# Final RMSNorm output path: gain applied from a broadcast row on VectorE after plain PE transposes, with single-engine evacuation and fewer start-up loads

A Trainium2 kernel in raw Bass, reviewed for correctness before it was run.

## The reference

~~~python
import math
import jax, jax.numpy as jnp
from jax import lax
import numpy as np
D_MODEL = 1024
BATCH = 1
SEQ = 512
DEPTH = 2
DEC_BATCH = 8
DEC_SEQ = 8
PAST_LEN = 4096
PAGE_SIZE = 128
D_MIX = D_MODEL
D_HALF = D_MIX // 2
LRU_HEADS = 8
LRU_HEAD_DIM = D_HALF // LRU_HEADS
LRU_CONV = 4
RG_C = 8.0
SC_CONV = 3
FFN_CONV = 3
D_FF = 2816
N_IN = 5 * D_HALF
EPS = 1e-6
kernel_name = "hybrid_rglru_shortconv_convffn_step"
def rmsnorm(x, g):
    xf = x.astype(jnp.float32)
    y = xf * lax.rsqrt(jnp.mean(xf * xf, axis=-1, keepdims=True) + EPS)
    return (y * g.astype(jnp.float32)).astype(x.dtype)
def causal_conv(x, buf, w):
    K = w.shape[0]
    T = x.shape[1]
    xp = jnp.concatenate([buf.astype(x.dtype), x], axis=1)
    y = xp[:, 0:T] * w[0]
    for k in range(1, K):
        y = y + xp[:, k:k + T] * w[k]
    return y, xp[:, T:]
def block_diag(x, w, b):
    B_, T_, _ = x.shape
    xh = x.reshape(B_, T_, LRU_HEADS, LRU_HEAD_DIM)
    y = jnp.einsum('bthi,hij->bthj', xh, w).reshape(B_, T_, D_HALF)
    return y + b
def rglru(x, r, i, lam, h0):
    xf = x.astype(jnp.float32)
    rf = r.astype(jnp.float32)
    if_ = i.astype(jnp.float32)
    log_a = -RG_C * rf * jax.nn.softplus(-lam.astype(jnp.float32))
    a = jnp.exp(log_a)
    mult = jnp.sqrt(-jnp.expm1(2.0 * log_a))
    b = mult * (if_ * xf)
    b = b.at[:, 0].add(a[:, 0] * h0.astype(jnp.float32))
    def comb(left, right):
        a1, b1 = left
        a2, b2 = right
        return a1 * a2, a2 * b1 + b2
    _, h = lax.associative_scan(comb, (a, b), axis=1)
    return h.astype(x.dtype), h[:, -1].astype(h0.dtype)
def layer(x, c, st_h, st_lc, st_sc, st_fc,
          w_ada, b_ada, norm1_g, norm2_g, w_in, lru_conv_w, lru_conv_b,
          lru_wa, lru_ba, lru_wx, lru_bx, lru_lambda, sc_conv_w, w_out,
          ffn_w_up, ffn_conv_w, ffn_w_down):
    mod = (jax.nn.silu(c) @ w_ada + b_ada)[:, None, :]
    sh1, sc1, g1, sh2, sc2, g2 = jnp.split(mod, 6, axis=-1)
    hn = rmsnorm(x, norm1_g) * (1.0 + sc1) + sh1
    proj = hn @ w_in
    xl, gl, bs, cs, hs = jnp.split(proj, 5, axis=-1)
    xc, new_lc = causal_conv(xl, st_lc, lru_conv_w)
    xc = xc + lru_conv_b
    r = jax.nn.sigmoid(block_diag(xc, lru_wa, lru_ba))
    ig = jax.nn.sigmoid(block_diag(xc, lru_wx, lru_bx))
    h_seq, h_last = rglru(xc, r, ig, lru_lambda, st_h)
    lru_out = h_seq * jax.nn.gelu(gl)
    zc, new_sc = causal_conv(cs * hs, st_sc, sc_conv_w)
    sc_out = bs * zc
    mix = jnp.concatenate([lru_out, sc_out], axis=-1) @ w_out
    x = x + g1 * mix
    hn2 = rmsnorm(x, norm2_g) * (1.0 + sc2) + sh2
    u, v = jnp.split(hn2 @ ffn_w_up, 2, axis=-1)
    uc, new_fc = causal_conv(u, st_fc, ffn_conv_w)
    x = x + g2 * ((jax.nn.gelu(uc) * v) @ ffn_w_down)
    return x, h_last, new_lc, new_sc, new_fc
def run_trunk(x, c, st_h, st_lc, st_sc, st_fc, w_ada, b_ada, norm1_g, norm2_g,
              w_in, lru_conv_w, lru_conv_b, lru_wa, lru_ba, lru_wx, lru_bx,
              lru_lambda, sc_conv_w, w_out, ffn_w_up, ffn_conv_w, ffn_w_down,
              final_g):
    hs, lcs, scs, fcs = [], [], [], []
    for l in range(DEPTH):
        x, h, lc, sc, fc = layer(
            x, c, st_h[l], st_lc[l], st_sc[l], st_fc[l],
            w_ada[l], b_ada[l], norm1_g[l], norm2_g[l], w_in[l], lru_conv_w[l],
            lru_conv_b[l], lru_wa[l], lru_ba[l], lru_wx[l], lru_bx[l],
            lru_lambda[l], sc_conv_w[l], w_out[l], ffn_w_up[l], ffn_conv_w[l],
            ffn_w_down[l])
        hs.append(h); lcs.append(lc); scs.append(sc); fcs.append(fc)
    y = rmsnorm(x, final_g)
    return y, jnp.stack(hs), jnp.stack(lcs), jnp.stack(scs), jnp.stack(fcs)
def setup_inputs(seed: int = 0) -> dict:
    key = jax.random.key(seed)
    ks = iter(jax.random.split(key, 40))
    nrm = lambda shape, s: jax.random.normal(next(ks), shape, jnp.float32) * s
    d = {}
    d["x_prompt"] = nrm((BATCH, SEQ, D_MODEL), 1.0)
    d["x_sample"] = nrm((DEC_BATCH, DEC_SEQ, D_MODEL), 1.0)
    d["c_prompt"] = nrm((BATCH, D_MODEL), 1.0)
    d["c_sample"] = nrm((DEC_BATCH, D_MODEL), 1.0)
    d["state_lru_h"] = nrm((DEPTH, DEC_BATCH, D_HALF), 0.5)
    d["state_lru_conv"] = nrm((DEPTH, DEC_BATCH, LRU_CONV - 1, D_HALF), 0.5)
    d["state_sc_conv"] = nrm((DEPTH, DEC_BATCH, SC_CONV - 1, D_HALF), 0.5)
    d["state_ffn_conv"] = nrm((DEPTH, DEC_BATCH, FFN_CONV - 1, D_FF), 0.5)
    d["w_ada"] = nrm((DEPTH, D_MODEL, 6 * D_MODEL), 0.5 * D_MODEL ** -0.5)
    d["b_ada"] = nrm((DEPTH, 6 * D_MODEL), 0.01)
    d["norm1_g"] = 1.0 + nrm((DEPTH, D_MODEL), 0.01)
    d["norm2_g"] = 1.0 + nrm((DEPTH, D_MODEL), 0.01)
    d["w_in"] = nrm((DEPTH, D_MODEL, N_IN), D_MODEL ** -0.5)
    d["lru_conv_w"] = nrm((DEPTH, LRU_CONV, D_HALF), LRU_CONV ** -0.5)
    d["lru_conv_b"] = nrm((DEPTH, D_HALF), 0.01)
    d["lru_wa"] = nrm((DEPTH, LRU_HEADS, LRU_HEAD_DIM, LRU_HEAD_DIM), LRU_HEAD_DIM ** -0.5)
    d["lru_ba"] = nrm((DEPTH, D_HALF), 0.01)
    d["lru_wx"] = nrm((DEPTH, LRU_HEADS, LRU_HEAD_DIM, LRU_HEAD_DIM), LRU_HEAD_DIM ** -0.5)
    d["lru_bx"] = nrm((DEPTH, D_HALF), 0.01)
    u = jax.random.uniform(next(ks), (DEPTH, D_HALF), jnp.float32, 0.9, 0.999)
    a0 = u ** (1.0 / RG_C)
    d["lru_lambda"] = jnp.log(a0) - jnp.log1p(-a0)
    d["sc_conv_w"] = nrm((DEPTH, SC_CONV, D_HALF), SC_CONV ** -0.5)
    d["w_out"] = nrm((DEPTH, D_MIX, D_MODEL), D_MIX ** -0.5)
    d["ffn_w_up"] = nrm((DEPTH, D_MODEL, 2 * D_FF), D_MODEL ** -0.5)
    d["ffn_conv_w"] = nrm((DEPTH, FFN_CONV, D_FF), FFN_CONV ** -0.5)
    d["ffn_w_down"] = nrm((DEPTH, D_FF, D_MODEL), D_FF ** -0.5)
    d["final_g"] = 1.0 + nrm((D_MODEL,), 0.01)
    return d
def reference(x_prompt, x_sample, c_prompt, c_sample, state_lru_h, state_lru_conv,
              state_sc_conv, state_ffn_conv, w_ada, b_ada, norm1_g, norm2_g, w_in,
              lru_conv_w, lru_conv_b, lru_wa, lru_ba, lru_wx, lru_bx, lru_lambda,
              sc_conv_w, w_out, ffn_w_up, ffn_conv_w, ffn_w_down, final_g):
    dt = x_prompt.dtype
    p_h = jnp.zeros((DEPTH, BATCH, D_HALF), dt)
    p_lc = jnp.zeros((DEPTH, BATCH, LRU_CONV - 1, D_HALF), dt)
    p_sc = jnp.zeros((DEPTH, BATCH, SC_CONV - 1, D_HALF), dt)
    p_fc = jnp.zeros((DEPTH, BATCH, FFN_CONV - 1, D_FF), dt)
    y_prompt, nh_p, nlc_p, nsc_p, nfc_p = run_trunk(
        x_prompt, c_prompt, p_h, p_lc, p_sc, p_fc, w_ada, b_ada, norm1_g, norm2_g,
        w_in, lru_conv_w, lru_conv_b, lru_wa, lru_ba, lru_wx, lru_bx, lru_lambda,
        sc_conv_w, w_out, ffn_w_up, ffn_conv_w, ffn_w_down, final_g)
    y_sample, nh_s, nlc_s, nsc_s, nfc_s = run_trunk(
        x_sample, c_sample, state_lru_h, state_lru_conv, state_sc_conv,
        state_ffn_conv, w_ada, b_ada, norm1_g, norm2_g, w_in, lru_conv_w,
        lru_conv_b, lru_wa, lru_ba, lru_wx, lru_bx, lru_lambda, sc_conv_w, w_out,
        ffn_w_up, ffn_conv_w, ffn_w_down, final_g)
    return (y_prompt, y_sample, nh_p, nlc_p, nsc_p, nfc_p, nh_s, nlc_s, nsc_s, nfc_s)
_drawn_inputs = setup_inputs
def setup_inputs(seed=0):
    import zlib
    import numpy as np
    out = dict(_drawn_inputs(seed))
    spreads = {}
    factors = {'norm1_g': 3.772,
     'norm2_g': 26.719,
     'lru_ba': 43.319,
     'lru_bx': 30.467,
     'final_g': 31.062,
     'lru_conv_b': 4.554}
    for name, (base, spread) in spreads.items():
        noise = np.random.default_rng([zlib.crc32(name.encode()), seed]).standard_normal(out[name].shape)
        drawn = base * np.exp(spread * noise) if base else spread * noise
        out[name] = __import__('jax').numpy.asarray(drawn.astype(out[name].dtype))
    for name, factor in factors.items():
        out[name] = (out[name] * factor).astype(out[name].dtype)
    return out
~~~

## The kernel before

This version passed the check below.

Parts that the change does not touch are left out, as marked.

~~~python
from contextlib import ExitStack
import concourse.bass as bass
from concourse import mybir
F32 = mybir.dt.float32
F32R = mybir.dt.float32r
ALU = mybir.AluOpType
ACT = mybir.ActivationFunctionType
P = 128
EPS = 1e-6
RG_C = 8.0
def hybrid_trunk_kernel(nc, a, o):
    L, D = a["w_ada"].shape[:2]
    SEQ = a["x_prompt"].shape[1]
    NB, TS = a["x_sample"].shape[:2]
    DH = a["lru_lambda"].shape[1]
    DFF = a["ffn_conv_w"].shape[2]
    HD = a["lru_wa"].shape[2]
    KX, KH, KF = D // P, DH // P, DFF // P
    HALF = (SEQ + NB * TS) // 2
    HP, HB = SEQ // 2, NB // 2
    HS = HALF - HP
    TOK = 2 * HALF
    PADS = 3
    SB0, SW = PADS + SEQ, PADS + TS
    PADW = SB0 + NB * SW
    NJ = 1 + NB
    GROUPS = [8, 8, KF - 16]
    NST_ = NB * TS
    assert (KX, KH, KF, HALF, NJ) == (8, 4, 22, 288, 9)
    V_BADA, V_N1, V_N2, V_CW, V_CB, V_BA, V_BX, V_LAM, V_SW = 0, 48, 56, 64, 80, 84, 88, 92, 96
    V_FW, V_SH, V_SLC, V_SSC, V_SF, V_SP, V_NSP, VN = 108, 174, 206, 302, 366, 718, 722, 726
    VT = [(0, 108, 4, 0), (1, 98, 4, 108), (2, 96, 4, 206), (3, 64, 4, 302),
          (4, 128, 5, 0), (5, 128, 5, 128), (6, 96, 5, 256)]
    N_LCS, N_SCS, N_HS, N_LCP, N_SCP, N_HP, N_FP, N_FS, NN = 0, 96, 160, 192, 204, 212, 216, 260, 612
    NST = [(0, 96), (96, 96), (192, 68), (260, 128), (388, 128), (516, 96)]
    NSO = [("lru_conv_s", 0, 0, 96, 0), ("sc_conv_s", 1, 0, 64, 0), ("lru_h_s", 1, 64, 32, 0),
# ... lines 37 to 39 left out
    T_CS, T_HS, T_BS, T_GL, T_WOUT = 4, 8, 12, 16, 20
    T_UP, T_DN = [28, 52, 76], [44, 68, 88]
    TL, PL = 96, 48
    MOD_SH1, MOD_G1, MOD_SH2, MOD_SC2, MOD_G2 = 0, 16, 24, 32, 40
    MOD_SC1 = 8
    with ExitStack() as ctx:
        def sb(name, shape, dt=F32):
            return ctx.enter_context(nc.sbuf_tensor(name, shape, dt))
        def sem(name):
            return ctx.enter_context(nc.semaphore(name))
        X = sb("X", [P, KX, 2, HALF])
        NH = sb("norm_hi", [P, KX, 2, HALF], F32R)
        NL = sb("norm_lo", [P, KX, 2, HALF], F32R)
        MH = sb("mid_hi", [P, 8, 2, HALF], F32R)
        ML = sb("mid_lo", [P, 8, 2, HALF], F32R)
        RAW = sb("w_raw", [P, 2, 8, 256])
        WH = sb("w_hi", [P, 2, 8, 256], F32R)
        WL = sb("w_lo", [P, 2, 8, 256], F32R)
        AW = sb("ada_w", [P, 2048])
        CT = sb("silu_c", [P, KX, 32])
        VEC = sb("vec", [P, L, VN])
        CUR = sb("vec_now", [P, VN])
        MOD = sb("mod", [P, 6 * KX, NJ])
        GS = sb("gain", [P, KX, NJ])
        BNEXT = sb("bias_next", [P, 16])
        ADS = sb("ada_rows", [P, 512])
        BLK = sb("gate_w", [P, 2, KH, P])
        IDN = sb("ident", [P, P])
        ONE = sb("ones", [P, P])
        AVG = sb("avg", [P, 1])
        EPST = sb("eps", [P, 1])
        STD = sb("std", [P, 6])
        RST = sb("rstd", [P, 6])
        FG = sb("final_gain", [P, KX])
        NS = sb("new_states", [P, NN])
        SMALL = sb("small", [P, 160])
        XTMP = sb("x_tmp", [P, 2, NST_])
        WORK = sb("work", [P, 15 * PADW])
        def wk(i):
            return WORK[:, i * PADW:(i + 1) * PADW]
        CIN = [wk(0), wk(1)]
        XC = [wk(2 + c) for c in range(KH)]
        Z = [wk(6 + c) for c in range(KH)]
        TR, TI, TT = wk(10), wk(11), wk(12)
        HID = [wk(13), wk(14)]
        UC, GE = [wk(2), wk(3)], [wk(4), wk(5)]
        ACC = wk(14)[:, 0:TOK]
        SQ = [wk(11)[:, 0:TOK], wk(12)[:, 0:TOK]]
        SQ0 = [NS[:, 0:TOK], CUR[:, 0:TOK]]
        RSS = wk(4)[:, 0:TOK]
        T1 = [wk(3)[:, 0:TOK], wk(5)[:, 0:TOK]]
        DIAG = WORK[:, 13 * PADW:13 * PADW + 6 * P].rearrange("p (i n) -> p i n", i=6)
        NSR = WORK[:, 7 * PADW:7 * PADW + 6 * P].rearrange("p (i n) -> p i n", i=6)
        GDIAG = WORK[:, 0:KX * P].rearrange("p (k n) -> p k n", k=KX)
        XROW = WORK[:, 0:6 * D].rearrange("p (a n) -> p a n", a=6)
        VROW = WORK[:, 6 * D:6 * D + 15 * P].rearrange("p (a n) -> p a n", a=15)
        RAWF = [RAW[:, i].rearrange("p k n -> p (k n)") for i in range(2)]
        EARLY = [(AW[:], None), (RAWF[0], None), (RAWF[1], None), (WORK[:, 0:2048], None), (WORK[:, 2048:4096], None),
                 (WORK[:, 4096:6144], None), (AW[:], 0), (WORK[:, 0:2048], 3)]
        YROW = [RAW[:, i // 2].rearrange("p k n -> p (k n)")[:, (i % 2) * D:(i % 2 + 1) * D] for i in range(4)] \
            + [AW[:, 0:D], AW[:, D:2 * D]]
        PS = ctx.enter_context(nc.psum_tensor("ps", [P, 8, 512], F32))
        B_R, B_I, B_MISC, B_ADA = 4, 5, 6, 7
        def halves(t):
            return t[:, 0:TOK].rearrange("p (h n) -> p h n", h=2)
        def pr(t3):
# ... lines 106 to 116 left out
        def perseq(v):
            return v.rearrange("p (h b u) -> p h b u", h=2, u=1).broadcast_to([P, 2, HB, TS])
        def token_tiles():
            return [(i, i // 2, (i % 2) * P, P) if i < 4 else (i, i - 4, HP, HS) for i in range(6)]
        tile_done = sem("tile_done")
        psum_free = [sem("psum_free0"), sem("psum_free1")]
        raw_full = [sem("raw_full0"), sem("raw_full1")]
        hi_done, lo_done = sem("hi_done"), sem("lo_done")
        ada_w_full, ada_slices = sem("ada_w_full"), sem("ada_slices")
        ada_rows_ready, ada_cols_done, mod_ready = sem("ada_rows_ready"), sem("ada_cols_done"), sem("mod_ready")
        blk_full, gate_done, gate_read, xc_ready = sem("blk_full"), sem("gate_done"), sem("gate_read"), sem("xc_ready")
        lru_act, m2_ready, scan_ready = sem("lru_act"), sem("m2_ready"), sem("scan_ready")
        conv_out, gelu_out = sem("conv_out"), sem("gelu_out")
        lru_prod, prod_hi, mid_ready = sem("lru_prod"), sem("prod_hi"), sem("mid_ready")
        norm_f, norm_hi, norm_ready = sem("norm_f"), sem("norm_hi_ready"), sem("norm_ready")
        x_ready, sq_ready, acc_ready = sem("x_ready"), sem("sq_ready"), sem("acc_ready")
        stat_done, std_ready, diag_ready, rs_done = sem("stat_done"), sem("std_ready"), sem("diag_ready"), sem("rs_done")
        ns_ready, ns_rows, ns_out, ns_stored = sem("ns_ready"), sem("ns_rows"), sem("ns_out"), sem("ns_stored")
        dve_step, act_step, pool_step = sem("dve_step"), sem("act_step"), sem("pool_step")
        c_in, x_in, ident_ready = sem("c_in"), sem("x_in"), sem("ident_ready")
        c_cols, c_sig, c_ready, v_cols, v_ready = sem("c_cols"), sem("c_sig"), sem("c_ready"), sem("v_cols"), sem("v_ready")
        x_cols, lam_e = sem("x_cols"), sem("lam_e")
        y_rstd = sem("y_rstd")
        y_gain, y_cols, y_out = sem("y_gain"), sem("y_cols"), sem("y_out")
        y_rows = [sem("y_rows_act"), sem("y_rows_dve")]
        early_full = [sem(f"early_full{k}") for k in range(KX)]
        v_in = [sem(f"v_in{l}") for l in range(L)]
        t1_ready, rs_copied, ns_read = sem("t1_ready"), sem("rs_copied"), sem("ns_read")
        NVEC = 16
        block = ctx.enter_context(nc.Block())
        def done(l, t):
            return l * TL + t + 5
        def read(l, t):
            return l * (TL // 2) + t // 2 + 2
        def vectors(engine, l):
            def rows(name):
                return a[name][l].rearrange("(k p) -> k p", p=P)
            fs = a["state_ffn_conv"][l].rearrange("b k (c p) -> (b k c) p", p=P)
            for i, r, src in (
# ... lines 156 to 159 left out
                    (0, V_SW, a["sc_conv_w"][l].rearrange("k (c p) -> (k c) p", p=P)),
                    (1, 0, a["ffn_conv_w"][l].rearrange("k (c p) -> (k c) p", p=P)),
                    (1, V_SH - V_FW, a["state_lru_h"][l].rearrange("b (c p) -> (b c) p", p=P)),
                    (2, 0, a["state_lru_conv"][l].rearrange("b k (c p) -> (b k c) p", p=P)),
                    (3, 0, a["state_sc_conv"][l].rearrange("b k (c p) -> (b k c) p", p=P)),
                    (4, 0, fs[0:128]), (5, 0, fs[128:256]), (6, 0, fs[256:352])):
                engine.dma_start(VROW[r:r + src.shape[0], 7 * l + i, :], src).then_inc(v_in[l], 16)
        @block.sync
        def _(sp):
            for r, src in ((0, a["c_prompt"]), (8, a["c_sample"])):
                src = src.rearrange("b (k p) -> (b k) p", p=P)
                sp.dma_start(VROW[r:r + src.shape[0], 14, :], src).then_inc(c_in, 16)
            sp.dma_start(VROW[72:80, 14, :], a["final_g"].rearrange("(k p) -> k p", p=P)).then_inc(c_in, 16)
            sp.dma_start(XROW[:, 0:4, :], a["x_prompt"][0].rearrange("(a p) n -> p a n", p=P)).then_inc(x_in, 16)
            xs = a["x_sample"].rearrange("b t n -> (b t) n")
            for h in range(2):
                sp.dma_start(XROW[0:HS, 4 + h, :], xs[h * HS:(h + 1) * HS, :]).then_inc(x_in, 16)
            ada0 = a["w_ada"][0].rearrange("(k p) c -> k p c", p=P)
            for k, (dst, after) in enumerate(EARLY):
                if k == 3:
                    sp.wait_ge(x_cols, KX)
                if after is not None:
                    sp.wait_ge(ada_slices, after + 2)
                sp.dma_start(dst, ada0[k, :, 0:2048]).then_inc(early_full[k], 16)
            sp.wait_ge(ada_slices, 4)
            def load(p, s, src):
                src = src.rearrange("o (k p) c -> p (o k) c", p=P)
                sp.wait_ge(lo_done, p + 1)
                sp.dma_start(RAW[:, s, 0:src.shape[1], :], src).then_inc(raw_full[s], 16)
            load(0, 0, a["w_in"][0:1, :, 0:256])
            with sp.Fori(0, L) as l:
# ... lines 191 to 196 left out
                for j in range(4):
                    load(l * PL + n, j % 2, a["w_out"][bass.ds(l, 1), :, 256 * j:256 * j + 256])
                    n += 1
                for g, K in enumerate(GROUPS):
                    with sp.Fori(0, K // 2) as q:
                        for s in range(2):
                            load(l * PL + q * 2 + (n + s), s,
                                 a["ffn_w_up"][bass.ds(l, 1), :, bass.ds(q * 256 + (8 * g * P + s * DFF), 256)])
                    n += K
                    for j in range(4):
                        load(l * PL + n, j % 2,
                             a["ffn_w_down"][bass.ds(l, 1), 8 * g * P:(8 * g + K) * P, 256 * j:256 * j + 256])
                        n += 1
                assert n == PL
                after = l * -1 + (L - 1)
                load(l * PL + n, 0, a["w_in"][bass.ds(after, 1), :, 0:256])
            ys = o["y_sample"].rearrange("b t n -> (b t) n")
            for i, h, t0, w in token_tiles():
                sp.wait_ge(y_rows[i % 2], i // 2 + 1)
                dst = o["y_prompt"][0, i * P:(i + 1) * P, :] if i < 4 else ys[h * HS:(h + 1) * HS, :]
                sp.dma_start(dst, YROW[i][0:w, :]).then_inc(y_out, 16)
            sp.wait_ge(y_out, 16 * 6)
        @block.gpsimd
        def _(pool):
            pool.sem_inc(ns_stored, 1)
            nc.gpsimd.memset(IDN[:], 0.0).then_inc(pool_step, 1)
            pool.wait_ge(pool_step, 1)
            nc.gpsimd.affine_select(out=IDN[:], in_=IDN[:], compare_op=ALU.not_equal, fill=1.0, base=0,
                                    pattern=[[-1, P]], channel_multiplier=1).then_inc(ident_ready, 1)
            nc.gpsimd.memset(ONE[:], 1.0).then_inc(ident_ready, 1)
            nc.gpsimd.memset(AVG[:], 1.0 / D).then_inc(ident_ready, 1)
# ... lines 228 to 257 left out
        def _(pe):
            T = nc.tensor
# ... lines 260 to 262 left out
            def chunk(i, s, k, xh, xl, start, stop):
# ... lines 264 to 269 left out
                return last
            def tile(pair, i, xh, xl, order, ready=None):
                if i % 2 == 0:
                    pe.wait_ge(lo_done, pair + (i // 2 + 3))
                pe.wait_ge(psum_free[i % 2], pair + (i // 2 + 1))
                for j, k in enumerate(order):
                    if ready is not None:
                        pe.wait_ge(ready[0], ready[1] + (j + 1))
                    last = chunk(i, i % 2, k, xh, xl, j == 0, j == len(order) - 1)
                last.then_inc(tile_done, 1)
            def first_quad(pair, ready, rs):
                half = KX // 2
                for k, tiles in [(k, range(4)) for k in range(half)] + \
# ... lines 283 to 285 left out
                    for i in tiles:
                        if k == 0:
                            if i % 2 == 0:
                                pe.wait_ge(lo_done, pair + (i // 2 + 3))
                            if i < 2:
                                pe.wait_ge(psum_free[i], pair + 1)
# ... lines 292 to 294 left out
                        if k == KX - 1:
                            last.then_inc(tile_done, 1)
            def ada_slice(n, k):
                src = EARLY[k][0] if n is None else AW
# ... lines 299 to 302 left out
                for g in range(4):
                    last = T.matmul(PS[32 * g:32 * g + 32, B_ADA, :], CT[:, k, :], src[:, g * 512:(g + 1) * 512],
                                    start=(k == 0), stop=(k == KX - 1))
                last.then_inc(ada_slices, 1)
            def ada_turn(m):
                pe.wait_ge(ada_rows_ready, m)
                for q in range(4):
                    last = T.transpose(PS[:, B_MISC, q * P:(q + 1) * P], ADS[:, q * P:(q + 1) * P], IDN[:])
                last.then_inc(ada_cols_done, 1)
            def norm_stats(m):
                pe.wait_ge(acc_ready, m)
                for i, h, t0, w in token_tiles():
                    last = T.matmul(PS[0:w, B_ADA, i:i + 1], ACC[:, h * HALF + t0:h * HALF + t0 + w], AVG[:],
                                    start=True, stop=True)
                last.then_inc(stat_done, 1)
            def norm_spread(m):
                pe.wait_ge(diag_ready, m)
                for i, h, t0, w in token_tiles():
                    last = T.matmul(PS[:, 6 + h, t0:t0 + w], ONE[0:w, :], DIAG[0:w, i, 0:w], start=True, stop=True)
                last.then_inc(rs_done, 1)
            pe.wait_ge(ident_ready, 4)
            pe.wait_ge(c_in, 48)
            T.transpose(PS[:, B_MISC, 0:80], VROW[0:80, 14, :], IDN[0:80, 0:80]).then_inc(c_cols, 1)
            pe.wait_ge(x_in, 48)
            for k in range(KX):
                if k >= 2:
                    pe.wait_ge(x_ready, k - 1)
                for i, h, t0, w in token_tiles():
                    last = T.transpose(PS[:, 2 * (k % 2) + h, t0:t0 + w], XROW[0:w, i, k * P:(k + 1) * P], IDN[0:w, 0:w])
                last.then_inc(x_cols, 1)
            norm_stats(1)
            pe.wait_ge(c_ready, 1)
            pe.wait_ge(std_ready, 1)
            for k in range(KX):
                ada_slice(None, k)
                if k == 2:
                    for l in range(L):
# ... lines 340 to 342 left out
                        for i, n, b, c in VT:
                            last = T.transpose(PS[:, b, c:c + n], VROW[0:n, 7 * l + i, :], IDN[0:n, 0:n])
                        last.then_inc(v_cols, 1)
            ada_turn(1)
            with pe.Fori(0, L) as l:
# ... lines 348 to 350 left out
                for t in range(4, T_UP[0]):
# ... lines 352 to 361 left out
                    if t == 4:
                        pe.wait_ge(psum_free[1], l * PL + 3)
                    if k == 0:
                        pe.wait_ge(ada_rows_ready, l * 3 + (i + 1))
                    ada_slice(l * 24 + (8 + 8 * i + k), k)
                    if t in (9, 11, 13, 15):
# ... lines 368 to 375 left out
                        for m, b in ((0, B_R), (1, B_I)):
                            T.matmul(PS[:, b, :], BLK[:, m, c, :], XC[c][:, PADS:SB0], start=True, stop=True)
                            T.matmul(PS[:, B_MISC, m * NST_:(m + 1) * NST_], BLK[:, m, c, :],
                                     spad(XC[c])[:, :, PADS:SW], start=True, stop=True).then_inc(gate_done, 1)
                pe.wait_ge(ada_rows_ready, l * 3 + 4)
                norm_stats(l * 2 + 2)
# ... lines 382 to 385 left out
                for g, K in enumerate(GROUPS):
# ... lines 387 to 391 left out
                    with pe.Fori(0, 2 if g < 2 else 1) as q:
                        for i in range(4):
                            tile(l * PL + q * 2 + T_DN[g] // 2, i, MH, ML, range(K),
                                 (mid_ready, l * 30 + made) if i == 0 else None)
                    if g == 2:
                        pe.wait_ge(ns_ready, l + 1)
                        pe.wait_ge(mod_ready, l * 3 + 4)
                        for i, (c0, n) in enumerate(NST):
                            last = T.transpose(PS[0:n, B_MISC if i < 4 else B_R, (i % 4) * P:(i % 4 + 1) * P],
                                               NS[:, c0:c0 + n], IDN[:])
                        last.then_inc(ns_rows, 1)
                        for i in range(4):
                            tile(l * PL + T_DN[g] // 2 + 2, i, MH, ML, range(K))
                    made += K
                pe.wait_ge(ns_read, l * 6 + 6)
                norm_stats(l * 2 + 3)
            for i, h, t0, w in token_tiles():
                s = i % 3
                if i >= 3:
                    pe.wait_ge(y_rows[(i - 3) % 2], (i - 3) // 2 + 1)
                for k in range(KX):
                    if i == 0:
                        pe.wait_ge(y_gain, k + 1)
                    last = T.matmul(PS[0:w, 2 * s + k // 4, (k % 4) * P:(k % 4 + 1) * P], X[:, k, h, t0:t0 + w],
                                    GDIAG[:, k], start=True, stop=True)
                last.then_inc(y_cols, 1)
        @block.scalar
        def _(act):
            A = nc.scalar.activation
            vectors(act, 0)
            def split(l, n, q=0):
                s = n % 2
                act.wait_ge(raw_full[s], l * (8 * PL) + q * 16 + 16 * (n // 2 + 1))
                act.wait_ge(tile_done, l * TL + q * 4 + (2 * n + 2))
                A(WH[:, s], RAW[:, s], ACT.Copy).then_inc(hi_done, 1)
            def ada_rows(m, first=False):
                act.wait_ge(ada_slices, m * 8 + 1)
                if not first:
                    act.wait_ge(ada_cols_done, m - 1)
                A(ADS[:], PS[:, B_ADA, :], ACT.Copy).then_inc(ada_rows_ready, 1)
            def std(m):
                act.wait_ge(stat_done, m)
                A(STD[:, 0:4], PS[:, B_ADA, 0:4], ACT.Sqrt, bias=EPST[:])
                A(STD[0:HS, 4:6], PS[0:HS, B_ADA, 4:6], ACT.Sqrt, bias=EPST[0:HS, :]).then_inc(std_ready, 1)
            def square(n, m, sq=SQ):
                act.wait_ge(x_ready, n + (m + 1))
                A(halves(sq[m % 2]), X[:, m], ACT.Square).then_inc(sq_ready, 1)
            def norm_round(m, n, sh):
                for k in range(KX):
                    act.wait_ge(t1_ready, n + (k + 1))
                    if k == 1:
                        A(halves(RSS), PS[:, 6:8, 0:HALF], ACT.Copy).then_inc(rs_copied, 1)
                    A(pr(NH[:, k]), pr(halves(T1[k % 2])), ACT.Identity, scale=GS[:, k, 0:1], bias=MOD[:, sh + k, 0:1])
                    act.wait_ge(norm_f, n + (k + 1))
                    A(NH[:, k, :, HP:HALF], halves(HID[k % 2])[:, :, HP:HALF], ACT.Copy).then_inc(norm_hi, 1)
            act.wait_ge(c_cols, 1)
            A(SMALL[:, 0:72], PS[:, B_MISC, 0:72], ACT.Sigmoid).then_inc(c_sig, 1)
            act.preload_act_table(ACT.Sqrt)
            for k in range(KX):
                square(0, k, SQ0)
            std(1)
            for l in range(L):
                act.wait_ge(v_cols, l + 1)
                A(VEC[:, l, 0:366], PS[:, 4, 0:366], ACT.Copy).then_inc(v_ready, 1)
                A(VEC[:, l, 366:718], PS[:, 5, 0:352], ACT.Copy).then_inc(v_ready, 1)
            act.wait_ge(v_ready, 2 * L)
            for l in range(L):
                A(SMALL[:, 80 + 4 * l:84 + 4 * l], VEC[:, l, V_LAM:V_LAM + 4], ACT.Abs).then_inc(act_step, 1)
            act.wait_ge(act_step, L)
            A(SMALL[:, 88:96], SMALL[:, 80:88], ACT.Exp, scale=-1.0).then_inc(lam_e, 1)
            split(0, 0)
            ada_rows(1, first=True)
            with act.Fori(0, L) as l:
                split(l, 1)
                norm_round(l * 2 + 1, l * 16, MOD_SH1)
                for c in range(KH):
# ... lines 468 to 470 left out
                    A(pp(CIN[c % 2]), pr(slot(c)), ACT.Copy)
                    A(sp4(CIN[c % 2]), sm(slot(c)), ACT.Copy).then_inc(psum_free[c % 2], 1)
                    if c == 1:
                        split(l, 2)
                split(l, 3)
                act.wait_ge(ns_stored, l + 1)
                for c in range(KH):
                    act.wait_ge(tile_done, done(l, T_CS + c))
                    A(pp(Z[c]), pr(slot(c % 2)), ACT.Copy)
                    A(sp4(Z[c]), sm(slot(c % 2)), ACT.Copy).then_inc(psum_free[c % 2], 1)
                    if c == 1:
                        split(l, 4)
                split(l, 5)
                def gates(c):
# ... lines 485 to 493 left out
                    A(TT[:, PADS:], TR[:, PADS:], ACT.Tanh, scale=CUR[:, V_SP + c:V_SP + c + 1])
                    A(TR[:, PADS:], TR[:, PADS:], ACT.Exp, scale=CUR[:, V_NSP + c:V_NSP + c + 1]).then_inc(lru_act, 1)
                    act.wait_ge(m2_ready, l * 4 + (c + 1))
                    A(TT[:, PADS:], TT[:, PADS:], ACT.Sqrt).then_inc(lru_act, 1)
                def sc_round(c):
                    act.wait_ge(psum_free[c % 2], read(l, T_BS + c))
                    A(MH[:, 4 + c], halves(HID[c % 2]), ACT.Copy).then_inc(prod_hi, 1)
                gates(0)
                split(l, 6)
# ... lines 503 to 513 left out
                for c in range(KH):
# ... lines 515 to 521 left out
                    act.wait_ge(lru_prod, l * 4 + (c + 1))
                    A(MH[:, c], halves(HID[c % 2]), ACT.Copy).then_inc(prod_hi, 1)
                ada_rows(l * 3 + 3)
                split(l, 11)
                act.preload_act_table(ACT.Sqrt)
                for m in range(KX):
                    if m == 7:
                        ada_rows(l * 3 + 4)
                    square(l * 16 + 8, m)
                    if m in (1, 3, 5):
                        split(l, 12 + m // 2)
                std(l * 2 + 2)
                act.preload_act_table(ACT.Gelu_apprx_tanh)
                split(l, T_UP[0] // 2 + 1)
                norm_round(l * 2 + 2, l * 16 + 8, MOD_SH2)
                def up_quad(g, q, made, v_slot):
                    if v_slot == 0:
                        split(l, T_UP[g] // 2 + 1, q)
                    for e in range(2):
                        act.wait_ge(tile_done, l * TL + q * 4 + (T_UP[g] + e + 5))
                        A(pp(CIN[e]), pr(slot(e)), ACT.Copy)
                        A(sp4(CIN[e]), sm(slot(e)), ACT.Copy).then_inc(psum_free[e], 1)
                    split(l, T_UP[g] // 2 + 2, q)
                    for e in range(2):
                        act.wait_ge(conv_out, l * KF + q * 2 + (made + e + 1))
                        A(GE[e][:, PADS:], UC[e][:, PADS:], ACT.Gelu_apprx_tanh).then_inc(gelu_out, 1)
                    for e in range(2):
                        act.wait_ge(psum_free[e], l * PL + q * 2 + (T_UP[g] // 2 + 3))
                        A(MH[:, bass.ds(q * 2 + e, 1)].rearrange("p o h n -> p (o h) n"), halves(HID[e]), ACT.Copy)\
                            .then_inc(prod_hi, 1)
                made = 0
                for g, K in enumerate(GROUPS):
# ... lines 554 to 564 left out
                    else:
                        act.preload_act_table(ACT.Sqrt)
                        for m in range(KX):
                            square(l * 16 + 16, m)
                            if m in (1, 3):
                                split(l, nd + 2 + m // 2)
                            if m == 5:
                                split(l, PL)
                            if m == 4:
                                act.wait_ge(ns_rows, l + 1)
                                for i, (c0, n) in enumerate(NST):
                                    A(NSR[0:n, i, :], PS[0:n, B_MISC if i < 4 else B_R, (i % 4) * P:(i % 4 + 1) * P],
                                      ACT.Copy).then_inc(ns_read, 1)
                        std(l * 2 + 3)
                    made += K
            for i, h, t0, w in token_tiles():
                s = i % 3
                if i % 2 == 0:
                    act.wait_ge(y_cols, i + 1)
                    act.wait_ge(y_rstd, 1)
                    A(YROW[i][0:w].rearrange("p (b n) -> p b n", b=2), PS[0:w, 2 * s:2 * s + 2, :], ACT.Copy,
                      scale=RST[0:w, i:i + 1]).then_inc(y_rows[0], 1)
        @block.vector
        def _(dve):
            V = nc.vector
            class Steps:
                base, n = 0, 0
                def __call__(self, ins):
                    ins.then_inc(dve_step, 1)
                    self.n += 1
                    dve.wait_ge(dve_step, self.base + self.n)
            step = Steps()
            dve.sem_inc(lo_done, 2)
            dve.sem_inc(psum_free[0], 1)
            dve.sem_inc(psum_free[1], 1)
            def split(l, n, q=0):
                s = n % 2
                dve.wait_ge(hi_done, l * PL + q * 2 + (n + 1))
                V.tensor_tensor(WL[:, s], RAW[:, s], WH[:, s].bitcast(F32), ALU.subtract).then_inc(lo_done, 1)
            def low(dst_lo, src, hi, signal):
                V.tensor_tensor(dst_lo, src, hi.bitcast(F32), ALU.subtract).then_inc(signal, 1)
# ... lines 606 to 635 left out
            def normalise(m, n, sh):
# ... lines 637 to 642 left out
                for k in range(KX):
                    f, t = halves(HID[k % 2]), halves(T1[k % 2])
                    V.tensor_tensor(sm(f), sm(t), perseq(GS[:, k, 1:NJ]), ALU.mult)
                    step(V.tensor_scalar(pr(f), pr(t), GS[:, k, 0:1], MOD[:, sh + k, 0:1], ALU.mult, ALU.add))
                    V.tensor_tensor(sm(f), sm(f), perseq(MOD[:, sh + k, 1:NJ]), ALU.add).then_inc(norm_f, 1)
                    if k < KX - 1:
                        if k == 1:
# ... lines 650 to 652 left out
                    low(NL[:, k], halves(HID[k % 2]), NH[:, k], norm_ready)
            def residual(wait, s, xm, mod, free, signal=None):
                dve.wait_ge(tile_done, wait)
                V.scalar_tensor_tensor(out=pr(xm), in0=pr(slot(s)), scalar=mod(0, 1), in1=pr(xm),
                                       op0=ALU.mult, op1=ALU.add)
                tmp = XTMP[:, s].rearrange("p (h b t) -> p h b t", h=2, t=TS)
                V.tensor_tensor(tmp, sm(slot(s)), perseq(mod(1, NJ)), ALU.mult).then_inc(psum_free[s], 1)
                dve.wait_ge(psum_free[s], free)
                ins = V.tensor_tensor(sm(xm), sm(xm), tmp, ALU.add)
                if signal is None:
                    step(ins)
                else:
                    ins.then_inc(signal, 1)
            def conv3(out, row, w):
                step(V.tensor_scalar(out[:, PADS:], row[:, PADS:], w(2), None, ALU.mult))
                for k in range(2):
                    ins = V.scalar_tensor_tensor(out=out[:, PADS:], in0=row[:, k + 1:PADW - 2 + k], scalar=w(k),
                                                 in1=out[:, PADS:], op0=ALU.mult, op1=ALU.add)
                    if k == 0:
                        step(ins)
                return ins
            step(V.memset(CT[:], 0.0))
            step(V.memset(STD[:], 1.0))
            dve.wait_ge(c_sig, 1)
            step(V.tensor_tensor(CT[:, :, 0], PS[:, B_MISC, 0:8], SMALL[:, 0:8], ALU.mult))
            step(V.tensor_tensor(CT[:, :, 1:NJ], PS[:, B_MISC, 8:72].rearrange("p (b k) -> p k b", k=KX),
                                 SMALL[:, 8:72].rearrange("p (b k) -> p k b", k=KX), ALU.mult))
            V.tensor_copy(FG[:], PS[:, B_MISC, 72:80]).then_inc(c_ready, 1)
            for k in range(KX):
                dve.wait_ge(x_cols, k + 1)
                V.tensor_copy(X[:, k], slot(k % 2)).then_inc(x_ready, 1)
                if k:
                    sum_square(0, k - 1, SQ0)
            sum_square(0, KX - 1, SQ0)
            dve.wait_ge(lam_e, 1)
            E, Zs, Z2, Q, M0 = (SMALL[:, c:c + 8] for c in (88, 96, 104, 112, 120))
            step(V.tensor_scalar(Q, E, 2.0, None, ALU.add))
            step(V.reciprocal(Q, Q))
            step(V.tensor_tensor(Zs, E, Q, ALU.mult))
            step(V.tensor_tensor(Z2, Zs, Zs, ALU.mult))
            step(V.tensor_scalar(Q, Z2, 1.0 / 17, None, ALU.mult))
            for d in (15, 13, 11, 9, 7, 5, 3):
                step(V.scalar_tensor_tensor(out=Q, in0=Q, scalar=1.0 / d, in1=Z2, op0=ALU.add, op1=ALU.mult))
# ... lines 696 to 713 left out
            with dve.Fori(0, L) as l:
# ... lines 715 to 835 left out
                def up_quad(g, q, made, v_slot):
                    if v_slot == 0:
                        split(l, T_UP[g] // 2 + 1, q)
                    for e in range(2):
                        row = CIN[e]
                        ch = bass.ds(q * 2 + (made + e), 1)
                        step(V.tensor_copy(spad(row)[:, :, 1:3], ssf[:, :, :, ch].rearrange("p b k o -> p b (k o)")))
                        dve.wait_ge(psum_free[e], l * PL + q * 2 + (T_UP[g] // 2 + 2))
                        V.tensor_copy(nfp[:, :, ch].rearrange("p k o -> p (k o)"), row[:, SB0 - 2:SB0])
                        V.tensor_copy(nfs[:, :, :, ch].rearrange("p b k o -> p b (k o)"), spad(row)[:, :, SW - 2:SW])
# ... lines 846 to 848 left out
                    for e in range(2):
                        dve.wait_ge(tile_done, l * TL + q * 4 + (T_UP[g] + 2 + e + 5))
                        dve.wait_ge(gelu_out, l * KF + q * 2 + (made + e + 1))
                        product(HID[e], pp(GE[e]), sp4(GE[e]), slot(v_slot + e), psum_free[e])
# ... lines 853 to 857 left out
                for g, K in enumerate(GROUPS):
# ... lines 859 to 885 left out
                    else:
# ... lines 887 to 892 left out
                        for m in range(KX):
                            residual(done(l, T_DN[g] + m), m % 2, X[:, m], lambda a_, b_, m=m: MOD[:, MOD_G2 + m, a_:b_],
                                     read(l, T_DN[g] + m), x_ready)
                            if m:
                                sum_square(l * 16 + 16, m - 1)
                            if m in (1, 3):
                                split(l, nd + 2 + m // 2)
                            if m == 5:
                                split(l, PL)
                        sum_square(l * 16 + 16, KX - 1)
                    made += K
                assert step.n == DVE_STEPS, step.n
            step.base, step.n = L * DVE_STEPS + before, 0
            for k in range(KX):
                V.tensor_scalar(GDIAG[:, k], IDN[:], FG[:, k:k + 1], None, ALU.mult).then_inc(y_gain, 1)
            dve.wait_ge(std_ready, 2 * L + 1)
            V.reciprocal(RST[:], STD[:]).then_inc(y_rstd, 1)
            dve.wait_ge(y_rstd, 1)
            for i, h, t0, w in token_tiles():
                s = i % 3
                if i % 2:
                    dve.wait_ge(y_cols, i + 1)
                    V.tensor_scalar(YROW[i][0:w].rearrange("p (b n) -> p b n", b=2), PS[0:w, 2 * s:2 * s + 2, :],
                                    RST[0:w, i:i + 1], None, ALU.mult).then_inc(y_rows[1], 1)
UP_STEPS = 6
DVE_STEPS = 180
_OUT = ["y_prompt", "y_sample", "new_lru_h_p", "new_lru_conv_p", "new_sc_conv_p", "new_ffn_conv_p",
        "new_lru_h_s", "new_lru_conv_s", "new_sc_conv_s", "new_ffn_conv_s"]
_INS = ["x_prompt", "x_sample", "c_prompt", "c_sample", "state_lru_h", "state_lru_conv", "state_sc_conv",
        "state_ffn_conv", "w_ada", "b_ada", "norm1_g", "norm2_g", "w_in", "lru_conv_w", "lru_conv_b", "lru_wa",
        "lru_ba", "lru_wx", "lru_bx", "lru_lambda", "sc_conv_w", "w_out", "ffn_w_up", "ffn_conv_w", "ffn_w_down",
        "final_g"]
def kernel(**inputs):
    import numpy as np
    import concourse.bacc as bacc
    from concourse.bass_utils import run_bass_kernel_spmd
    nc = bacc.Bacc("TRN2", target_bir_lowering=False, num_devices=1)
    arrays, a, o = {}, {}, {}
    for name in _INS:
        arrays["in_" + name] = x = np.ascontiguousarray(inputs[name])
        a[name] = nc.dram_tensor("in_" + name, x.shape, mybir.dt.from_np(x.dtype), kind="ExternalInput").ap()
    L, DB, _, DH = inputs["state_lru_conv"].shape
    DFF = inputs["state_ffn_conv"].shape[3]
# ... lines 936 to 938 left out
    for name, shape in zip(_OUT, shapes):
        o[name] = nc.dram_tensor("out_" + name, tuple(shape), F32, kind="ExternalOutput").ap()
# ... lines 941 to 944 left out
~~~

## The change

The final normalisation no longer folds `final_g` into diagonal matrices that PE multiplies by. PE now transposes `X` back to token rows. VectorE applies the per-token `RST` and a broadcast gain row `FGB` in one `scalar_tensor_tensor` per token tile. `final_g` is loaded late, as a 128-partition broadcast into free `WORK` space, so the start-up load, the `FG` copy, the `GDIAG` builds and the split of output rows between ScalarE and VectorE all go away. One ScalarE weight split is also moved ahead of the Gelu table preload.

~~~diff
--- before.py
+++ after.py
@@ -69,9 +69,8 @@
         AVG = sb("avg", [P, 1])
         EPST = sb("eps", [P, 1])
         STD = sb("std", [P, 6])
         RST = sb("rstd", [P, 6])
-        FG = sb("final_gain", [P, KX])
         NS = sb("new_states", [P, NN])
         SMALL = sb("small", [P, 160])
         XTMP = sb("x_tmp", [P, 2, NST_])
         WORK = sb("work", [P, 15 * PADW])
@@ -89,9 +88,9 @@
         RSS = wk(4)[:, 0:TOK]
         T1 = [wk(3)[:, 0:TOK], wk(5)[:, 0:TOK]]
         DIAG = WORK[:, 13 * PADW:13 * PADW + 6 * P].rearrange("p (i n) -> p i n", i=6)
         NSR = WORK[:, 7 * PADW:7 * PADW + 6 * P].rearrange("p (i n) -> p i n", i=6)
-        GDIAG = WORK[:, 0:KX * P].rearrange("p (k n) -> p k n", k=KX)
+        FGB = WORK[:, 0:D]
         XROW = WORK[:, 0:6 * D].rearrange("p (a n) -> p a n", a=6)
         VROW = WORK[:, 6 * D:6 * D + 15 * P].rearrange("p (a n) -> p a n", a=15)
         RAWF = [RAW[:, i].rearrange("p k n -> p (k n)") for i in range(2)]
         EARLY = [(AW[:], None), (RAWF[0], None), (RAWF[1], None), (WORK[:, 0:2048], None), (WORK[:, 2048:4096], None),
@@ -135,11 +134,9 @@
         dve_step, act_step, pool_step = sem("dve_step"), sem("act_step"), sem("pool_step")
         c_in, x_in, ident_ready = sem("c_in"), sem("x_in"), sem("ident_ready")
         c_cols, c_sig, c_ready, v_cols, v_ready = sem("c_cols"), sem("c_sig"), sem("c_ready"), sem("v_cols"), sem("v_ready")
         x_cols, lam_e = sem("x_cols"), sem("lam_e")
-        y_rstd = sem("y_rstd")
-        y_gain, y_cols, y_out = sem("y_gain"), sem("y_cols"), sem("y_out")
-        y_rows = [sem("y_rows_act"), sem("y_rows_dve")]
+        fg_in, y_cols, y_rows, y_out = sem("fg_in"), sem("y_cols"), sem("y_rows"), sem("y_out")
         early_full = [sem(f"early_full{k}") for k in range(KX)]
         v_in = [sem(f"v_in{l}") for l in range(L)]
         t1_ready, rs_copied, ns_read = sem("t1_ready"), sem("rs_copied"), sem("ns_read")
         NVEC = 16
@@ -168,9 +165,8 @@
         def _(sp):
             for r, src in ((0, a["c_prompt"]), (8, a["c_sample"])):
                 src = src.rearrange("b (k p) -> (b k) p", p=P)
                 sp.dma_start(VROW[r:r + src.shape[0], 14, :], src).then_inc(c_in, 16)
-            sp.dma_start(VROW[72:80, 14, :], a["final_g"].rearrange("(k p) -> k p", p=P)).then_inc(c_in, 16)
             sp.dma_start(XROW[:, 0:4, :], a["x_prompt"][0].rearrange("(a p) n -> p a n", p=P)).then_inc(x_in, 16)
             xs = a["x_sample"].rearrange("b t n -> (b t) n")
             for h in range(2):
                 sp.dma_start(XROW[0:HS, 4 + h, :], xs[h * HS:(h + 1) * HS, :]).then_inc(x_in, 16)
@@ -209,11 +205,13 @@
                         n += 1
                 assert n == PL
                 after = l * -1 + (L - 1)
                 load(l * PL + n, 0, a["w_in"][bass.ds(after, 1), :, 0:256])
+            sp.wait_ge(lo_done, L * PL + 3)
+            sp.dma_start(FGB, a["final_g"].rearrange("(u n) -> u n", u=1).broadcast_to([P, D])).then_inc(fg_in, 16)
             ys = o["y_sample"].rearrange("b t n -> (b t) n")
             for i, h, t0, w in token_tiles():
-                sp.wait_ge(y_rows[i % 2], i // 2 + 1)
+                sp.wait_ge(y_rows, i + 1)
                 dst = o["y_prompt"][0, i * P:(i + 1) * P, :] if i < 4 else ys[h * HS:(h + 1) * HS, :]
                 sp.dma_start(dst, YROW[i][0:w, :]).then_inc(y_out, 16)
             sp.wait_ge(y_out, 16 * 6)
         @block.gpsimd
@@ -320,10 +318,10 @@
                 for i, h, t0, w in token_tiles():
                     last = T.matmul(PS[:, 6 + h, t0:t0 + w], ONE[0:w, :], DIAG[0:w, i, 0:w], start=True, stop=True)
                 last.then_inc(rs_done, 1)
             pe.wait_ge(ident_ready, 4)
-            pe.wait_ge(c_in, 48)
-            T.transpose(PS[:, B_MISC, 0:80], VROW[0:80, 14, :], IDN[0:80, 0:80]).then_inc(c_cols, 1)
+            pe.wait_ge(c_in, 32)
+            T.transpose(PS[:, B_MISC, 0:72], VROW[0:72, 14, :], IDN[0:72, 0:72]).then_inc(c_cols, 1)
             pe.wait_ge(x_in, 48)
             for k in range(KX):
                 if k >= 2:
                     pe.wait_ge(x_ready, k - 1)
@@ -407,14 +405,11 @@
                 norm_stats(l * 2 + 3)
             for i, h, t0, w in token_tiles():
                 s = i % 3
                 if i >= 3:
-                    pe.wait_ge(y_rows[(i - 3) % 2], (i - 3) // 2 + 1)
+                    pe.wait_ge(y_rows, i - 2)
                 for k in range(KX):
-                    if i == 0:
-                        pe.wait_ge(y_gain, k + 1)
-                    last = T.matmul(PS[0:w, 2 * s + k // 4, (k % 4) * P:(k % 4 + 1) * P], X[:, k, h, t0:t0 + w],
-                                    GDIAG[:, k], start=True, stop=True)
+                    last = T.transpose(PS[0:w, 2 * s + k // 4, (k % 4) * P:(k % 4 + 1) * P], X[:, k, h, t0:t0 + w], IDN[:])
                 last.then_inc(y_cols, 1)
         @block.scalar
         def _(act):
             A = nc.scalar.activation
@@ -530,10 +525,10 @@
                     square(l * 16 + 8, m)
                     if m in (1, 3, 5):
                         split(l, 12 + m // 2)
                 std(l * 2 + 2)
+                split(l, T_UP[0] // 2 + 1)
                 act.preload_act_table(ACT.Gelu_apprx_tanh)
-                split(l, T_UP[0] // 2 + 1)
                 norm_round(l * 2 + 2, l * 16 + 8, MOD_SH2)
                 def up_quad(g, q, made, v_slot):
                     if v_slot == 0:
                         split(l, T_UP[g] // 2 + 1, q)
@@ -576,15 +571,8 @@
                                     A(NSR[0:n, i, :], PS[0:n, B_MISC if i < 4 else B_R, (i % 4) * P:(i % 4 + 1) * P],
                                       ACT.Copy).then_inc(ns_read, 1)
                         std(l * 2 + 3)
                     made += K
-            for i, h, t0, w in token_tiles():
-                s = i % 3
-                if i % 2 == 0:
-                    act.wait_ge(y_cols, i + 1)
-                    act.wait_ge(y_rstd, 1)
-                    A(YROW[i][0:w].rearrange("p (b n) -> p b n", b=2), PS[0:w, 2 * s:2 * s + 2, :], ACT.Copy,
-                      scale=RST[0:w, i:i + 1]).then_inc(y_rows[0], 1)
         @block.vector
         def _(dve):
             V = nc.vector
             class Steps:
@@ -674,11 +662,10 @@
             step(V.memset(CT[:], 0.0))
             step(V.memset(STD[:], 1.0))
             dve.wait_ge(c_sig, 1)
             step(V.tensor_tensor(CT[:, :, 0], PS[:, B_MISC, 0:8], SMALL[:, 0:8], ALU.mult))
-            step(V.tensor_tensor(CT[:, :, 1:NJ], PS[:, B_MISC, 8:72].rearrange("p (b k) -> p k b", k=KX),
-                                 SMALL[:, 8:72].rearrange("p (b k) -> p k b", k=KX), ALU.mult))
-            V.tensor_copy(FG[:], PS[:, B_MISC, 72:80]).then_inc(c_ready, 1)
+            (V.tensor_tensor(CT[:, :, 1:NJ], PS[:, B_MISC, 8:72].rearrange("p (b k) -> p k b", k=KX),
+                                 SMALL[:, 8:72].rearrange("p (b k) -> p k b", k=KX), ALU.mult)).then_inc(c_ready, 1)
             for k in range(KX):
                 dve.wait_ge(x_cols, k + 1)
                 V.tensor_copy(X[:, k], slot(k % 2)).then_inc(x_ready, 1)
                 if k:
@@ -902,19 +889,17 @@
                         sum_square(l * 16 + 16, KX - 1)
                     made += K
                 assert step.n == DVE_STEPS, step.n
             step.base, step.n = L * DVE_STEPS + before, 0
-            for k in range(KX):
-                V.tensor_scalar(GDIAG[:, k], IDN[:], FG[:, k:k + 1], None, ALU.mult).then_inc(y_gain, 1)
             dve.wait_ge(std_ready, 2 * L + 1)
-            V.reciprocal(RST[:], STD[:]).then_inc(y_rstd, 1)
-            dve.wait_ge(y_rstd, 1)
+            step(V.reciprocal(RST[:], STD[:]))
+            dve.wait_ge(fg_in, 16)
             for i, h, t0, w in token_tiles():
                 s = i % 3
-                if i % 2:
-                    dve.wait_ge(y_cols, i + 1)
-                    V.tensor_scalar(YROW[i][0:w].rearrange("p (b n) -> p b n", b=2), PS[0:w, 2 * s:2 * s + 2, :],
-                                    RST[0:w, i:i + 1], None, ALU.mult).then_inc(y_rows[1], 1)
+                dve.wait_ge(y_cols, i + 1)
+                V.scalar_tensor_tensor(out=YROW[i][0:w].rearrange("p (b n) -> p b n", b=2), in0=PS[0:w, 2 * s:2 * s + 2, :],
+                                       scalar=RST[0:w, i:i + 1], in1=FGB[0:w].rearrange("p (b n) -> p b n", b=2),
+                                       op0=ALU.mult, op1=ALU.mult).then_inc(y_rows, 1)
 UP_STEPS = 6
 DVE_STEPS = 180
 _OUT = ["y_prompt", "y_sample", "new_lru_h_p", "new_lru_conv_p", "new_sc_conv_p", "new_ffn_conv_p",
         "new_lru_h_s", "new_lru_conv_s", "new_sc_conv_s", "new_ffn_conv_s"]
~~~

## The check

The check is the build for the chip, then a run in the instruction-level simulator with its race detector on. The run must end, and the outputs must be finite and agree with the reference within bounds. The ways it can end:

A. it passes
B. a data race: two accesses to the same memory (SBUF, PSUM or DRAM) that nothing orders, a PSUM bank conflict among them
C. a semaphore race: a wait that different increments can meet, or an increment or clear that is not ordered with a wait and can change what the wait sees
D. deadlock or hang: instructions wait on each other for ever, whether the build finds the cycle, the simulator stops, or the run times out
E. NaN or inf turns up in an output or on the way
F. wrong values: finite, but they differ from the reference by more than the check allows
G. a read of memory that was never written or still holds another tile's data, or an access out of bounds
H. the build refuses the kernel: no space, an operand or instruction that the hardware rules do not allow, or a check of the builder such as low-precision accumulation
I. the chip stops the program with an error

## The review, before the run

**FGB space against earlier users (the riskiest place).** `PADW` is 515 + 8·11 = 603, so `WORK[:, 0:1024]` covers `wk(0)` and most of `wk(1)`, which are the two `CIN` rows. The writer is now a DMA from SP, ordered only by `sp.wait_ge(lo_done, L * PL + 3)`.

`lo_done` starts at 2. It gains one for split 0 and 48 for each layer, so its final value is 2 + 1 + 96 = 99, which is exactly the wait. The last increment is `split(l, PL)` at `m == 5` of the last residual. That comes after every `conv3` and state copy that reads `CIN` in VectorE order.

ScalarE's `CIN` writes are ordered before those reads by `psum_free`. After that split and until its wait for `fg_in`, VectorE touches in `WORK` only `ACC` (`wk(14)`) and `SQ` (`wk(11)`, `wk(12)`). ScalarE touches `SQ` and `STD`; its writes of `NSR` (from column 4221) come earlier, at `m == 4`. None of these overlap `FGB`. PE's early weight reads from `WORK[:, 0:2048]` precede tiles that VectorE has already waited for.

**The removed `y_gain` wait.** It used to hold PE's first output matmul behind VectorE's loop. PE now goes straight from `norm_stats(l * 2 + 3)` to the transposes. That call waits for `acc_ready` 5, raised by the last `sum_square`, after all eight residuals. So `X` is final; VectorE has itself waited for `psum_free` on both slots by then, so banks 0–3 are read out. Bank 4 held new-state rows, and `pe.wait_ge(ns_read, l * 6 + 6)` covers it. Bank 5 was last read earlier in the layer. ScalarE's remaining `std` reads bank 7, which the output does not use.

**Output bank rotation.** Tile i uses banks 2(i%3) and 2(i%3)+1. Tiles 3, 4 and 5 wait for `y_rows` 1, 2 and 3, which are the evacuations of tiles 0, 1 and 2. VectorE alone increments `y_rows`, six times. SP waits for 1 to 6, and `y_out` reaches 96.

**YROW.** RAW slots were last read by splits 95 and 96. VectorE waited for `hi_done` before doing its own reads. `AW` was last read by PE before `y_cols`. Safe.

**Start-up.** Two DMAs give `c_in` 32, and `VROW[0:72]` is exactly 8 + 64 rows. No shown reader needs columns 72:80. `c_ready` now rides on the second `CT` product. The memset and column 0 were stepped before it, so PE sees all of `CT`. It is also VectorE's last read of `B_MISC` there.

**Step count.** One `step` fewer before the loop, one more after it. The post-loop base `L * DVE_STEPS + before` was present but unused before. It is right if `before` is taken from `step.n` and not reassigned; that line is not shown. This deserves the least trust, because a fixed number would hang.

**Layout and rules.** Bank k//4, column (k%4)·128 + p is feature 128k + p, matching `FGB`. The transpose is [128, w] to [w, 128] with a 128×128 identity, all fp32, as for `NS`. The `scalar_tensor_tensor` has one PSUM input, within the VectorE limit in the Trainium skill's PSUM page, and all operands start at partition 0. The DRAM source repeats with step 0 on the partition dimension, which that skill's DMA page allows for sources.

**Numerics and initialisation.** x·rstd·g is the reference formula. `STD` was preset to 1.0, so `RST` has no unwritten rows. `step` orders `RST` before its use, and `fg_in` 16 matches one DMA.

**ScalarE reorder.** `split` is a Copy, and it keeps its place between `std` and `norm_round`. No wait changes order.

A 88%, B 4%, C 1%, D 3%, E 0.5%, F 1%, G 0.5%, H 1.5%, I 0.5%
Forecast: A

## The result

The version passed the check.

## Why

The result is a pass. No earlier try is printed for this change, and no run with a part left out, so the reasons below come from the printed lines.

**`FGB` over the `CIN` rows.** `PADW` is 515 + 8·11 = 603, so `FGB = WORK[:, 0:D]` covers columns 0 to 1023: all of `wk(0)` and most of `wk(1)`. SP issues the load after `sp.wait_ge(lo_done, L * PL + 3)`, which is 99. `lo_done` gets 2 from `dve.sem_inc(lo_done, 2)`, one for split 0 and 48 for each of two layers, so 99 is its final value.

VectorE makes that last increment inside the last residual, after its final reads of `CIN`. `ACC`, `SQ` and `NSR` start at columns 8442, 6633 and 4221, so nothing printed that runs later touches the row. A value of 100 would never be met: SP would stop before issuing the load, and VectorE, later in its own code, would stop at `dve.wait_ge(fg_in, 16)` (not run).

**PE without `y_gain`.** The first output transposes follow `norm_stats(l * 2 + 3)`, whose first line is `pe.wait_ge(acc_ready, m)`. In the last layer m is 5. VectorE reaches that last `sum_square` after all eight residuals, which wrote `X` and read the product banks. `pe.wait_ge(ns_read, l * 6 + 6)` covers bank 4. Transposes placed above this call would have raced with the residual (not run).

**Bank rotation.** Six tiles share three bank pairs. Tiles 3, 4 and 5 wait for `y_rows` 1, 2 and 3, because the line says `i - 2`. VectorE alone raises the semaphore, in tile order. With `i - 3`, tile 3 would wait for 0 and write banks that VectorE may still be reading (not run).

**Start-up counts.** Dropping the `final_g` load leaves two DMAs on `c_in`, and the wait fell from 48 to 32 with it. A wait left at 48 would hang PE before its first transpose (not run). `c_ready` moved to the second `CT` product, and the memset and column 0 are stepped ahead of it, so PE sees all of `CT`.

**`step` after the loop.** VectorE has one step fewer before the loop and one new step after it. The line that sets `before` is left out above. The pass rules out a value too high, since the wait would then never be met.

**Layout and operands.** Within a tile's bank pair, bank k // 4, column (k % 4)·128 + p is feature 128k + p, the order of `FGB`. The new `scalar_tensor_tensor` takes one PSUM input, and `RST` and `FGB` both start at partition 0.

**What the evidence does not settle.** The bodies of `sum_square` and `slot`, and parts of the GpSimd and VectorE code, are left out above. The place where `acc_ready` is raised, the banks behind each slot and the number of VectorE splits behind the final count of 99 are therefore inferred, with the pass consistent with them. Whether the change is faster is not shown.

## On a chip

A simulator pass does not show how the late broadcast load of `final_g` and the single-engine evacuation are timed on silicon; nothing shown measures either. The Trainium skill's PSUM page says that two engines in one bank and quadrant at once raise an error on the chip, so the output phase rests there on the same `y_cols` and `y_rows` waits, and its first three tiles on `acc_ready` and `ns_read` as well. No chip run is shown.

## The review in hindsight

The forecast was right. The deciding step was to replace each removed order with a named one: `acc_ready` 5 in place of `y_gain`, `y_rows` 1 to 3 for the three bank pairs, and `lo_done` counted to exactly 99 for the space under `FGB`.

One sentence is too strong: "ordered only by `sp.wait_ge(lo_done, L * PL + 3)`". SP's last `load` runs just before it with p = 96, and its own line `sp.wait_ge(lo_done, p + 1)` already requires 97. If `nd` is `T_DN[g] // 2`, that count is reached at `m == 1` of the last residual, which is also after the last `CIN` reads. By the printed code the explicit wait is then a margin, and the place was less exposed than the review made it.

The review put least trust in the `step` base, which uses `before`, whose defining line is left out above. It named the consequence of a fixed number, a hang, and the pass excludes that.

## What to carry to other kernels

When a change removes a semaphore, name for each access it ordered the wait that now orders it, even if that wait sits in a helper called just before. When a buffer moves onto old scratch space, compute its column range, list the last reader and writer on every engine, and check that the guarding wait orders each of them and can be met by the semaphore's final count. When a DMA or a step is removed, recount every wait on that semaphore: a threshold above the highest count that can be reached hangs, and one too low can let an access through early.
